# A change to a kernel

A Trainium2 kernel in Tile. Each change is traced through the code before it is run; then its result is given, and at the end why.

## The inputs

From the reference program:

~~~python
D_MODEL = 1024
BATCH = 1
SEQ = 256
DEPTH = 1
CONV_DIM = 512
CONV_GROUPS = 8
CONV_K = 3
HGRN_HEADS = 4
HGRN_DK = 128
HGRN_DV = 128
HGRN_FDIM = HGRN_HEADS * HGRN_DK
HGRN_VDIM = HGRN_HEADS * HGRN_DV
CHUNK = 32
N_BRANCH = 2
IN_COL_SIZES = (CONV_DIM, CONV_DIM, CONV_DIM,
                HGRN_FDIM, HGRN_FDIM, HGRN_FDIM, HGRN_VDIM, HGRN_VDIM,
                D_MODEL, D_MODEL)
IN_COLS = 3 * CONV_DIM + 3 * HGRN_FDIM + 2 * HGRN_VDIM + N_BRANCH * D_MODEL
N_EXPERTS = 32
TOP_K = 4
D_FF = D_MODEL
SWIGLU_ALPHA = 1.702
SWIGLU_LIMIT = 7.0
MOE_BLOCK = 256
DN_ALPHA = (2.0 * DEPTH) ** 0.25
DN_BETA = (8.0 * DEPTH) ** -0.25
LN_EPS = 1e-5
RMS_EPS = 1e-6
kernel_name = "hybrid_conv_hgrn2_moe_deepnorm_encoder"
_drawn_inputs = setup_inputs
def setup_inputs(seed: int = 0) -> dict:
    key = jax.random.key(seed)
    ks = jax.random.split(key, 20)
    f32 = jnp.float32
    def nrm(k, shape, s):
        return jax.random.normal(k, shape, f32) * s
    return {
        "x": nrm(ks[0], (BATCH, SEQ, D_MODEL), 1.0),
        "w_in": nrm(ks[1], (DEPTH, D_MODEL, IN_COLS), D_MODEL ** -0.5),
        "conv_w": nrm(ks[2], (DEPTH, CONV_K, CONV_DIM), CONV_K ** -0.5),
        "p_a": nrm(ks[3], (DEPTH, CONV_DIM, D_MODEL), CONV_DIM ** -0.5),
        "hgrn_lb_logits": nrm(ks[4], (2, DEPTH + 1, HGRN_FDIM), 0.3),
        "hgrn_norm_w": 1.0 + nrm(ks[5], (DEPTH, HGRN_VDIM), 0.02),
        "p_b": nrm(ks[6], (DEPTH, HGRN_VDIM, D_MODEL), HGRN_VDIM ** -0.5),
        "w_o": nrm(ks[7], (DEPTH, D_MODEL, D_MODEL), D_MODEL ** -0.5 * DN_BETA),
        "ln1_g": 1.0 + nrm(ks[8], (DEPTH, D_MODEL), 0.02),
        "ln1_b": nrm(ks[9], (DEPTH, D_MODEL), 0.02),
        "w_router": nrm(ks[10], (DEPTH, D_MODEL, N_EXPERTS), D_MODEL ** -0.5),
        "b_router": nrm(ks[11], (DEPTH, N_EXPERTS), 0.01),
        "w1": nrm(ks[12], (DEPTH, N_EXPERTS, D_MODEL, 2 * D_FF), D_MODEL ** -0.5),
        "b1": nrm(ks[13], (DEPTH, N_EXPERTS, 2 * D_FF), 0.01),
        "w2": nrm(ks[14], (DEPTH, N_EXPERTS, D_FF, D_MODEL), D_FF ** -0.5 * DN_BETA),
        "b2": nrm(ks[15], (DEPTH, N_EXPERTS, D_MODEL), 0.01),
        "ln2_g": 1.0 + nrm(ks[16], (DEPTH, D_MODEL), 0.02),
        "ln2_b": nrm(ks[17], (DEPTH, D_MODEL), 0.02),
    }
def setup_inputs(seed=0):
    import zlib
    import numpy as np
    out = dict(_drawn_inputs(seed))
    spreads = {}
    factors = {'hgrn_lb_logits': 5.659,
     'hgrn_norm_w': 8.0,
     'b_router': 3.28,
     'b1': 8.0,
     'b2': 8.0,
     'ln2_g': 2.857,
     'ln2_b': 2.874}
    for name, (base, spread) in spreads.items():
        noise = np.random.default_rng([zlib.crc32(name.encode()), seed]).standard_normal(out[name].shape)
        drawn = base * np.exp(spread * noise) if base else spread * noise
        out[name] = __import__('jax').numpy.asarray(drawn.astype(out[name].dtype))
    for name, factor in factors.items():
        out[name] = (out[name] * factor).astype(out[name].dtype)
    return out
~~~

## The kernel

This version passes the check below. Parts that the changes do not touch are left out, as marked.

~~~python
from contextlib import ExitStack
import concourse.bass as bass
import concourse.tile as tile
from concourse import mybir
from concourse._compat import with_exitstack
from concourse.bass import ds
from concourse.masks import make_identity
F32 = mybir.dt.float32
BF16 = mybir.dt.bfloat16
I32 = mybir.dt.int32
U32 = mybir.dt.uint32
F32R = mybir.dt.float32r
AF = mybir.ActivationFunctionType
OP = mybir.AluOpType
AX = mybir.AxisListType
P = 128
T = 256
NT = T // P
DM = 1024
NK = DM // P
NH = 4
CH = 32
NCH = T // CH
NE = 32
TOPK = 4
DFF = 1024
CAP = 64
OFF = 1024.0
NA, NB, NC_, ND = 4, 9, 4, 4
DN_ALPHA = 2.0 ** 0.25
LIMIT = 7.0
SW_ALPHA = 1.702
LN_EPS = 1e-5
RMS_EPS = 1e-6
@with_exitstack
def encoder(ctx: ExitStack, tc: tile.TileContext, x, w_in, conv_w, p_a, lbl, norm_w, p_b, w_o, ln1_g, ln1_b,
# ... lines 37 to 42 left out
    mm = nc.tensor.matmul
    H2 = 2 * P
    const = ctx.enter_context(tc.tile_pool(name="const", bufs=1))
    psum = ctx.enter_context(tc.tile_pool(name="psum", bufs=4, space=bass.MemoryType.PSUM))
    chunks_a = ctx.enter_context(tc.tile_pool(name="chunks_a", bufs=NA, side="right"))
    mix_ctx = ExitStack()
    m1 = mix_ctx.enter_context(tc.tile_pool(name="operands", bufs=1))
    sp = mix_ctx.enter_context(tc.tile_pool(name="split", bufs=3))
    m2_ctx = ExitStack()
    mp = m2_ctx.enter_context(tc.tile_pool(name="mixer", bufs=1))
    rt = ctx.enter_context(tc.tile_pool(name="routing", bufs=1, side="right"))
    chunks_b = ctx.enter_context(tc.tile_pool(name="chunks_b", bufs=NB, side="right"))
    chunks_c = ctx.enter_context(tc.tile_pool(name="chunks_c", bufs=NC_, side="right"))
    def bank(tag, name):
        return psum.tile([P, 512], F32, name=name, tag=tag)
    def rows_chunk(src, k, pool=chunks_a, cuts=1):
        ck = pool.tile([P, 2048], F32, name="ck")
        if k == 1:
            nc.sync.dma_start(ck, src)
            return ck
        v, src = ck.rearrange("p (k f) -> p k f", k=k), src.rearrange("(k p) f -> p k f", p=P)
        for i in range(cuts):
            ks = slice(i * k // cuts, (i + 1) * k // cuts)
            nc.sync.dma_start(v[:, ks], src[:, ks])
        return v
    xs = const.tile([P, NT, DM], F32, name="xs")
    nc.sync.dma_start(xs[:, 0, :], x[0:P, :])
    nc.sync.dma_start(xs[:, 1, :], x[P:T, :])
    xh = m1.tile([P, NK, T], F32R, name="xh", tag="xh")
    xl = m1.tile([P, NK, T], F32R, name="xl", tag="xl")
    yah = m1.tile([P, 4, T], F32R, name="yah", tag="yah")
    yal = m1.tile([P, 4, T], F32R, name="yal", tag="yal")
    ybh = m1.tile([P, 4, T], F32R, name="ybh", tag="ybh")
    ybl = m1.tile([P, 4, T], F32R, name="ybl", tag="ybl")
    NR = 64
    rows = mp.tile([NR, P], F32, name="rows")
    def load_rows():
        nc.sync.dma_start(rows[0:16, :], lbl.rearrange("a l (h d) -> (a l h) d", d=P))
        nc.sync.dma_start(rows[16:28, :], conv_w.rearrange("k (j d) -> (k j) d", d=P))
        nc.sync.dma_start(rows[28:32, :], norm_w.rearrange("a (h d) -> (a h) d", d=P))
        nc.sync.dma_start(rows[32:40, :], ln1_g.rearrange("a (k d) -> (a k) d", d=P))
        nc.sync.dma_start(rows[40:48, :], ln1_b.rearrange("a (k d) -> (a k) d", d=P))
        nc.sync.dma_start(rows[48:56, :], ln2_g.rearrange("a (k d) -> (a k) d", d=P))
        nc.sync.dma_start(rows[56:64, :], ln2_b.rearrange("a (k d) -> (a k) d", d=P))
    ident = const.tile([P, P], F32, name="ident")
    make_identity(nc, ident)
    mhalf = const.tile([P, 2], F32, name="mhalf")
    nc.vector.memset(mhalf, -0.5)
    seg = mp.tile([P, 2 * T], F32, name="seg")
    nc.vector.memset(seg, 1.0)
    nc.vector.memset(seg.rearrange("p (c t) -> p c t", t=CH)[:, :, 0:1], 0.0)
    smask_f = mp.tile([P, 2, NT, CH], F32, name="smask_f")
    nc.vector.memset(smask_f, 1.0)
    for c4 in range(4):
# ... lines 97 to 101 left out
    smask = mp.tile([P, 2, NT, CH], U32, name="smask")
    nc.vector.tensor_copy(smask, smask_f)
    tri = const.tile([P, P], BF16, name="tri")
# ... lines 105 to 109 left out
    ones_sq = const.tile([P, P], BF16, name="ones_sq")
    nc.vector.memset(ones_sq, 1.0)
    iota_e = const.tile([P, NE], F32, name="iota_e")
    nc.gpsimd.iota(iota_e, pattern=[[1, NE]], base=0, channel_multiplier=0, allow_small_or_imprecise_dtypes=True)
    iota_s = const.tile([P, CAP], F32, name="iota_s")
    nc.gpsimd.iota(iota_s, pattern=[[1, CAP]], base=-int(OFF), channel_multiplier=0,
                   allow_small_or_imprecise_dtypes=True)
    ones_row = const.tile([1, P], F32, name="ones_row")
    nc.vector.memset(ones_row, 1.0)
    stack = const.tile([P, NE], F32, name="stack")
# ... lines 120 to 122 left out
    sel = const.tile([96, NE], BF16, name="sel")
    nc.vector.tensor_copy(sel, stack[0:96, :])
    cols = const.tile([P, NR], F32, name="cols")
    lg4 = cols[:, 0:16].rearrange("p (a l h) -> p a l h", a=2, l=2)
    taps = cols[:, 16:28].rearrange("p (k j) -> p k j", k=3)
    nw = cols[:, 28:32]
    g1c, b1c, g2c, b2c = cols[:, 32:40], cols[:, 40:48], cols[:, 48:56], cols[:, 56:64]
    lb = mp.tile([P, 2, NH], F32, name="lb")
    oml = mp.tile([P, 2, NH], F32, name="oml")
    def constants():
        cp = bank("b", "cp")
        nc.tensor.transpose(cp[:, 0:NR], rows, ident[0:NR, 0:NR])
        yield
        nc.vector.tensor_copy(cols, cp[:, 0:NR])
        lmax = mp.tile([P, 2, NH], F32, name="lmax")
        nc.vector.tensor_max(lmax, lg4[:, :, 0], lg4[:, :, 1])
        lex = mp.tile([P, 2, 2, NH], F32, name="lex")
        for l in range(2):
            nc.vector.tensor_sub(lex[:, :, l], lg4[:, :, l], lmax)
        nc.scalar.activation(lex, lex, AF.Exp)
        yield
        lsum = mp.tile([P, 2, NH], F32, name="lsum")
        nc.vector.tensor_add(lsum, lex[:, :, 0], lex[:, :, 1])
        nc.vector.reciprocal(lsum, lsum)
        nc.vector.tensor_mul(lb, lex[:, :, 0], lsum)
        nc.vector.tensor_scalar(oml, lb, -1.0, 1.0, op0=OP.mult, op1=OP.add)
        yield
    def mm3(dst, pairs, start, stop):
        todo = [(st[a], mv[b]) for a, b in ((0, 0), (0, 1), (1, 0)) for st, mv in pairs]
        for i, (st, mv) in enumerate(todo):
            mm(dst, st, mv, start=start and i == 0, stop=stop and i == len(todo) - 1, skip_group_check=True)
    def two_parts(hi, lo, src, eng):
        nc.scalar.copy(hi, src)
        eng.tensor_tensor(lo, src, hi, op=OP.subtract)
    assert (NB, NC_) == (9, 4)
    hold_c = [chunks_c.tile([P, 2048], F32, name="ck") for _ in range(NC_)]
    cc = hold_c[0][:, 0:512].rearrange("p (i t) -> p i t", i=2)
    z = hold_c[0][:, 512:1028].rearrange("p (i t) -> p i t", i=2)
    dgs = hold_c[0][:, 1028:1540].rearrange("p (i n e) -> p i n e", i=2, n=NT)
    qT, gwT = (hold_c[1][:, i * 1024:(i + 1) * 1024].rearrange("p (h t) -> p h t", h=NH) for i in range(2))
    sg = [hold_c[2 + q // 2][:, q % 2 * 1024:(q % 2 + 1) * 1024].rearrange("p (i n t) -> p i n t", i=2, n=2)
          for q in range(4)]
    hold = [chunks_b.tile([P, 2048], F32, name="ck") for _ in range(NB)]
    half_of = lambda n, i: hold[n][:, i * 1024:(i + 1) * 1024]
    dirs = lambda n, i: half_of(n, i).rearrange("p (d h t) -> p d h t", d=2, h=2)
    xx0, sig1, omf, qt, kt, kd, sig0, lf = [dirs(*n) for n in ((0, 0), (0, 1), (1, 0), (3, 0), (3, 1), (4, 0), (8, 0),
                                                              (8, 1))]
    sig, xxs = [sig0, sig1], [xx0, sig0]
    dec = half_of(1, 1).rearrange("p (d t) -> p d t", d=2)
    kns = half_of(4, 1).rearrange("p (i d n e) -> p i d n e", i=2, d=2, n=NT)
    vm = hold[5].rearrange("p (n h c e) -> p n h c e", n=NT, h=2, c=4)
    Ss = [hold[6 + i].rearrange("p (d c e) -> p d c e", d=2, c=NCH) for i in range(2)]
    vs = rt.tile([P, 2, NT, 2, P], F32, name="v", tag="xg")
    cfs = rt.tile([P, 2, 2, NT, CH], F32, name="cf", tag="oneh", bufs=2)
    ybs = [rt.tile([P, NT, P], F32, name="yb", tag=t, bufs=n) for t, n in (("oneh", 2), ("oh", 1))]
    nc.gpsimd.memset(vm, 0.0)
    nc.gpsimd.memset(dgs, 0.0)
    mxh = mxl = None
    op_, held = [], []
    steps, loads, loaded = [], [], []
    later, tasks, parts, last_use = [], [], {}, {}
    def add_load(load):
        loads.append(load)
        return len(loads) - 1
    def add_step(ck, view, shape, products, after=None, tiles=None):
        last_use[ck] = len(steps)
        steps.append((ck, view, shape, products, after, tiles))
    def load_on(n):
        while len(loaded) < len(loads) and (len(loaded) < NA or last_use[len(loaded) - NA] < n):
            loaded.append(loads[len(loaded)]())
    def split(n):
        ck, view, shape, _, _, tiles = steps[n]
        src = view(loaded[ck])
        if tiles:
            hi, lo = tiles()
        else:
            hi = sp.tile([P] + shape, F32R, name="hi")
            lo = sp.tile([P] + shape, F32R, name="lo")
        nc.scalar.copy(hi, src)
        (nc.gpsimd if n % 4 == 3 and n < 56 else nc.vector).tensor_tensor(lo, src, hi, op=OP.subtract)
        parts[n] = (hi, lo)
    ahead, PF = [], [26, 31, 32, 35, 36, 38, 39, 40, 42, 47, 47, 53, 58, 58]
    pools = {"a": chunks_a, "b": chunks_b, "c": chunks_c}
    ring = "b" * NB + "c" * NC_ + "a" * NA + "d" * ND
    turn = [0]
    def slot():
        turn[0] += 1
        return pools[ring[(turn[0] - 1) % len(ring)]]
    def load_w1_part(e, k):
        return rows_chunk(w1[e, k * P:(k + 1) * P, :], 1, slot())
    def load_w2_part(e, q):
        return rows_chunk(w2[e, 2 * q * P:(2 * q + 2) * P, :], 2, slot())
    def load_ahead():
        e, j = divmod(len(ahead), NK + 4)
        ahead.append(load_w1_part(e, j) if j < NK else load_w2_part(e, j - NK))
    def run(first, last):
        for n in range(first, last):
            if n + 2 < len(steps):
# ... lines 221 to 236 left out
    def project(c0, after, natural=False):
        state = {}
        def half(h):
            def products(w, i):
                if h == 0 and i == 0:
                    state["ps"] = bank("a", "pj").rearrange("p (i f) -> p i f", i=2)
                pv = state["ps"]
                s = slice(i * P, (i + 1) * P)
                if natural:
                    pairs = [((xh[:, k, s], xl[:, k, s]), (w[0][:, k - 4 * h, :], w[1][:, k - 4 * h, :]))
                             for k in range(4 * h, 4 * h + 4)]
                else:
                    pairs = [((w[0][:, k - 4 * h, s], w[1][:, k - 4 * h, s]), (xh[:, k, :], xl[:, k, :]))
                             for k in range(4 * h, 4 * h + 4)]
                mm3(pv[:, i, :], pairs, h == 0 and i == 0, h == 1)
            return products
        ck = add_load(lambda: rows_chunk(w_in[:, c0:c0 + H2], NK, cuts=2 if c0 == 1536 else 1))
# ... lines 254 to 256 left out
    def got_q(p):
        def f(ps):
            hs = slice(2 * p, 2 * p + 2)
            nc.scalar.activation(qT[:, hs, :], ps, AF.Sigmoid)
            later.append(lambda: nc.vector.tensor_mul(qT[:, hs, :], qT[:, hs, :], ps))
        return f
    def got_f(p, d):
        def f(ps):
            nc.scalar.activation(sig[p][:, d], ps, AF.Sigmoid)
        return f
    def got_i(p):
        def f(ps):
            nc.vector.tensor_copy(vs[:, p], ps.rearrange("p n (h e) -> p n h e", h=2))
        return f
    def factors(p):
        s = sig[p]
        for d in range(2):
            for h2 in range(2):
                h = 2 * p + h2
                nc.vector.tensor_scalar(s[:, d, h2], s[:, d, h2], oml[:, d, h:h + 1], lb[:, d, h:h + 1], op0=OP.mult,
                                        op1=OP.add)
        yield
        yield
        nc.scalar.activation(lf, s, AF.Ln)
        nc.gpsimd.tensor_scalar(omf, s, -1.0, 1.0, op0=OP.mult, op1=OP.add)
        yield
        yield
        lff = lf.rearrange("p d h t -> p d (h t)")
        nc.vector.tensor_tensor_scan(dec[:, 0, :], seg, lff[:, 0, :], 0.0, op0=OP.mult, op1=OP.add)
        nc.vector.tensor_tensor_scan(dec[:, 1, ::-1], seg, lff[:, 1, ::-1], 0.0, op0=OP.mult, op1=OP.add)
        yield
        yield
        p0, nchk = dec.ap[0], 2 * NCH
        b4 = dec.rearrange("p d (c t) -> p d c t", t=CH)
        bref = bass.AP(tensor=dec.tensor, offset=dec.offset + CH // 2 - 1, ap=[p0, [2 * T + 1, 2], [CH, nchk], [0, CH]])
        blast = bass.AP(tensor=dec.tensor, offset=dec.offset + CH - 1, ap=[p0, [2 * T - CH + 1, 2], [CH, nchk], [0, CH]])
        flat = lambda z: z.rearrange("p d h t -> p (d h t)")
        four = lambda z: z.rearrange("p d h (c t) -> p d (h c) t", t=CH)
        xx = xxs[p]
        nc.vector.tensor_tensor(four(xx), b4, bref, op=OP.subtract)
        nc.gpsimd.tensor_tensor(four(kd), blast, b4, op=OP.subtract)
        yield
        yield
        qb = qT[:, None, 2 * p:2 * p + 2, :].to_broadcast([P, 2, 2, T])
        nc.scalar.activation(flat(qt), flat(xx), AF.Exp)
        yield
        nc.scalar.activation(flat(kt), flat(xx), AF.Exp, scale=-1.0)
        nc.vector.tensor_mul(qt, qt, qb)
        yield
        nc.scalar.activation(flat(kd), flat(kd), AF.Exp)
        nc.vector.tensor_mul(kt, kt, omf)
        yield
        nc.scalar.activation(flat(lf), dec.rearrange("p d t -> p (d t)"), AF.Exp)
        nc.gpsimd.tensor_tensor(kd, kd, omf, op=OP.mult)
        yield
        nc.gpsimd.tensor_tensor(xx, lf, qb, op=OP.mult)
        for c4 in range(4):
            r = slice(c4 * CH, (c4 + 1) * CH)
            nc.vector.tensor_copy(vm[r, :, :, c4, :], vs[r, p])
        yield
    def head(h):
        p, h2 = h // 2, h % 2
        v, qp, eb, dg, kn, S, yb = vs[:, p], xxs[p], lf, dgs[:, h2], kns[:, h2], Ss[h2], ybs[h2]
        sc = bank("b", "sc")[:, 0:2 * NT * CH].rearrange("p (d n t) -> p d n t", d=2, n=NT)
        for d in range(2):
            for tt in range(NT):
# ... lines 323 to 332 left out
        yield
        nc.scalar.copy(kn, kv4)
        nc.vector.copy_predicated(cf, smask, sc)
        for c4 in range(4):
            r = slice(c4 * CH, (c4 + 1) * CH)
            nc.vector.tensor_add(dg[r, :, r], cf[r, 0], cf[r, 1])
        yield
        for i in range(2):
            kvp = []
            for d in range(2):
                tt = i if d == 0 else 1 - i
                kvp.append(bank("b", "kvp").rearrange("p (c e) -> p c e", c=4))
                mm(kvp[d], kn[:, d, tt, :], vm[:, tt, h2, :, :], start=True, stop=True)
            yield
            for n in range(4 * i, min(4 * i + 4, NCH - 1)):
                for d in range(2):
                    step = 1 if d == 0 else -1
                    c = (0 if d == 0 else NCH - 1) + step * n
                    if n == 0:
                        nc.vector.tensor_copy(S[:, d, c + step, :], kvp[d][:, c % 4, :])
                    else:
                        last = c * CH + (CH - 1 if d == 0 else 0)
                        nc.vector.scalar_tensor_tensor(S[:, d, c + step, :], S[:, d, c, :],
                                                       eb[:, d, h2, last:last + 1], kvp[d][:, c % 4, :], op0=OP.mult,
                                                       op1=OP.add)
            yield
        o = bank("b", "o")[:, 0:NT * P].rearrange("p (n e) -> p n e", n=NT)
        for tt in range(NT):
            mm(o[:, tt, :], dg[:, tt, :], v[:, tt, h2, :], start=True, stop=False, skip_group_check=True)
            todo = [(d, tt * 4 + c4) for d in range(2) for c4 in range(4)
                    if (d, tt * 4 + c4) not in ((0, 0), (1, NCH - 1))]
            for d, c in todo:
                c4 = c % 4
# ... lines 366 to 368 left out
        ss = mp.tile([P, NT], F32, name="ss", bufs=2)
        for tt in range(NT):
            nc.scalar.activation(yb[:, tt, :], o[:, tt, :], AF.Square, accum_out=ss[:, tt:tt + 1])
        yield
        nc.vector.tensor_scalar(ss, ss, 1.0 / P, RMS_EPS, op0=OP.mult, op1=OP.add)
        rs = mp.tile([P, NT], F32, name="rs", bufs=2)
        nc.gpsimd.tensor_tensor(rs, ss, mhalf[:, 0:NT], op=OP.pow)
        yield
        for tt in range(NT):
            nc.vector.tensor_scalar(yb[:, tt, :], o[:, tt, :], rs[:, tt:tt + 1], None, op0=OP.mult)
        yield
        tp = bank("b", "ytp")
        for tt in range(NT):
            nc.tensor.transpose(tp[:, tt * P:(tt + 1) * P], yb[:, tt, :], ident)
        yield
        yt = yb.rearrange("p n e -> p (n e)")
        nc.vector.tensor_mul(yt, tp[:, 0:T], gwT[:, h, :])
        yield
        two_parts(ybh[:, h, :], ybl[:, h, :], yt, nc.gpsimd)
    def got_c(p):
        def f(ps):
            nc.scalar.copy(cc, ps)
            nc.gpsimd.memset(z[:, :, 0:1], 0.0)
            nc.gpsimd.memset(z[:, :, T + 1:T + 2], 0.0)
        return f
    def got_h(p):
        def f(ps):
            nc.vector.tensor_mul(z[:, :, 1:T + 1], cc, ps)
            def conv():
                for i in range(2):
                    j = 2 * p + i
                    nc.vector.tensor_scalar(cc[:, i], z[:, i, 0:T], taps[:, 0, j:j + 1], None, op0=OP.mult)
                    for n in (1, 2):
                        nc.vector.scalar_tensor_tensor(cc[:, i], z[:, i, n:n + T], taps[:, n, j:j + 1], cc[:, i],
                                                       op0=OP.mult, op1=OP.add)
            later.append(conv)
        return f
    def got_b(p):
        def f(ps):
            nc.vector.tensor_mul(cc, cc, ps)
            later.append(lambda: two_parts(yah[:, 2 * p:2 * p + 2, :], yal[:, 2 * p:2 * p + 2, :], cc, nc.gpsimd))
        return f
    def got_g(p):
        def f(ps):
            hs = slice(2 * p, 2 * p + 2)
            nc.scalar.activation(gwT[:, hs, :], ps, AF.Sigmoid)
            def silu():
                for i in range(2):
                    h = 2 * p + i
                    nc.vector.scalar_tensor_tensor(gwT[:, h, :], gwT[:, h, :], nw[:, h:h + 1], ps[:, i, :],
                                                   op0=OP.mult, op1=OP.mult)
            later.append(silu)
        return f
    def got_gate(q, i):
        return lambda ps: nc.scalar.activation(sg[q][:, i], ps, AF.Sigmoid)
    wr = const.tile([P, NK, NE], F32, name="wr")
    br_col = mp.tile([NE, 1], F32, name="br_col")
    bsp = const.tile([96, 2 * DM], BF16, name="bsp")
    rrow = const.tile([P, 2, NE], F32, name="rrow")
    def load_small():
        nc.sync.dma_start(wr, w_r.rearrange("(k p) e -> p k e", p=P))
        nc.sync.dma_start(br_col, b_r.rearrange("a e -> e a"))
        yield
    def biases():
        def load(src):
            bf = half_of(2, len(bfs) % 2)[0:96]
            for r in range(3):
                nc.sync.dma_start(bf[r * NE:(r + 1) * NE, :], src)
            return bf
        bfs = []
        for i in range(2):
            bfs.append(load(b1[:, i * DM:(i + 1) * DM]))
        yield
        for i in range(2):
            bf, dst = bfs[i], bsp[:, i * DM:(i + 1) * DM]
            nc.scalar.copy(dst, bf)
            yield
            for n in (2 * NE, NE):
                nc.gpsimd.tensor_tensor(bf[0:n], bf[0:n], dst[0:n], op=OP.subtract)
                yield
                nc.scalar.copy(dst[0:n], bf[0:n])
            yield
    def router_constants():
        gb = cols[:, 32:48].rearrange("p (i k) -> p k i", i=2)
        pe_ = bank("b", "pe_")
        for k in range(NK):
            g = slice(k % 4 * NE, (k % 4 + 1) * NE)
            mm(pe_[g, 0:2], wr[:, k, :], gb[:, k, :], start=k < 4, stop=k >= 4)
        yield
        nc.vector.tensor_tensor(wr, wr, g1c[:, :, None].to_broadcast([P, NK, NE]), op=OP.mult)
        rcol = mp.tile([P, 2], F32, name="rcol")
        nc.vector.tensor_copy(rcol, pe_[:, 0:2])
        nc.vector.tensor_add(rcol[0:NE, 1:2], rcol[0:NE, 1:2], br_col)
        yield
        pr_ = bank("b", "pr_")
        for i in range(2):
            mm(pr_[:, i * NE:(i + 1) * NE], rcol[:, 1 - i:2 - i].to_broadcast([P, P]), stack, start=True, stop=True)
        yield
        nc.vector.tensor_copy(rrow, pr_[:, 0:2 * NE].rearrange("p (i e) -> p i e", i=2))
        yield
    def branch(q, i):
# ... lines 470 to 473 left out
        def products(wp, jj):
            if jj == 0:
                state["ps"] = bank("a", "ab").rearrange("p (i t) -> p i t", i=2)
            s = slice(jj * P, (jj + 1) * P)
            mm3(state["ps"][:, jj, :], [((wp[0][:, k, s], wp[1][:, k, s]), (yh[:, k, :], yl[:, k, :]))
                                        for k in range(4)], jj == 0, True)
        def after():
            nc.vector.tensor_mul(sg[q][:, i], sg[q][:, i], state["ps"])
            if i:
                nc.vector.tensor_tensor(sg[q][:, 0], sg[q][:, 0], sg[q][:, 1], op=OP.add)
                two_parts(mxh[:, 2 * q:2 * q + 2, :], mxl[:, 2 * q:2 * q + 2, :], sg[q][:, 0], nc.vector)
        add_step(branch_ck[i], lambda ck: ck[:, :, (q % 2) * H2:(q % 2 + 1) * H2], [4, H2], products, after)
    branch_ck = {}
    def out_step(k):
        if k % 2 == 0:
            branch_ck["o"] = add_load(lambda: rows_chunk(w_o[k * P:(k + 2) * P, :], 2))
        def products(w, tt):
            if k >= 4:
                if tt:
                    held.append((k, w))
                return
            if k == 0 and tt == 0:
                op_.extend([bank("b", f"op{n}{i}") for i in range(2)] for n in range(NT))
            for i in range(2):
                c, s = slice(i * 512, (i + 1) * 512), slice(tt * P, (tt + 1) * P)
                mm3(op_[tt][i], [((mxh[:, k, s], mxl[:, k, s]), (w[0][:, c], w[1][:, c]))], k == 0, False)
        tiles = None
        if k >= 6:
            tags = ("yah", "yal") if k == 6 else ("ybh", "ybl")
            tiles = lambda: [m1.tile([P, 1024], F32R, name=f"wo{k}{i}", tag=t) for i, t in enumerate(tags)]
        add_step(branch_ck["o"], lambda ck: ck[:, k % 2, :], [1024], products, None, tiles)
# ... lines 505 to 526 left out
    for k in range(NK):
        out_step(k)
    tasks += [[0.5, constants(), 1], [3, load_small(), 2], [7, factors(0), 1], [13.5, head(0), 1],
              [14.5, head(1), 1], [20.5, factors(1), 1], [28, head(2), 1], [29, head(3), 1], [8, biases(), 4],
              [44, router_constants(), 2]]
    ENG = {mybir.EngineType.SP, mybir.EngineType.PE, mybir.EngineType.Activation, mybir.EngineType.DVE,
           mybir.EngineType.Pool}
    with tc.manual_schedule(engines=ENG):
        loaded.append(loads[0]())
        load_rows()
        load_on(0)
        tps = [bank("ab"[kk % 2], "tp").rearrange("p (k t) -> p k t", k=2) for kk in range(NK // 2)]
        for tt in range(NT):
            for k in range(NK):
                nc.tensor.transpose(tps[k // 2][:, k % 2, tt * P:(tt + 1) * P], xs[:, tt, k * P:(k + 1) * P], ident)
        for kk in range(NK // 2):
            two_parts(xh[:, 2 * kk:2 * kk + 2, :], xl[:, 2 * kk:2 * kk + 2, :], tps[kk], nc.vector)
            if kk == 1:
                split(0)
        split(1)
        run(0, n_in)
        mxh = m1.tile([P, NK, T], F32R, name="mxh", tag="xh")
        mxl = m1.tile([P, NK, T], F32R, name="mxl", tag="xl")
# ... lines 550 to 553 left out
    def wo_part(tt, i, part):
        c, s = slice(i * 512, (i + 1) * 512), slice(tt * P, (tt + 1) * P)
        for k, w in part:
            mm3(op_[tt][i], [((mxh[:, k, s], mxl[:, k, s]), (w[0][:, c], w[1][:, c]))], False, k == NK - 1)
    def moe_tile(n):
        shape, dt, bufs = {"g": ([P, 512], F32, 1), "s": ([P, 512], F32, 1), "a": ([P, 512], F32, 1),
                           "aT": ([P, 4, P], F32, 1), "gT": ([P, 2, NT, P], F32, 1),
                           "ys0": ([P, 512], F32, 1), "ys1": ([P, 512], F32, 1),
                           "gated": ([P, NT, 3, CAP], F32, 1), "xg": ([P, NK, 2 * CAP], F32, 1),
                           "oneh": ([P, NT, 2, CAP], F32, 2)}[n]
        return (rt if n in ("xg", "oneh") else ep).tile(shape, dt, name=n, tag=n, bufs=bufs)
    def swiglu(gl, ln):
        g, s, a = moe_tile("g"), moe_tile("s"), moe_tile("a")
        nc.vector.tensor_scalar(g, gl, LIMIT, None, op0=OP.min)
        nc.scalar.activation(s, g, AF.Sigmoid, scale=SW_ALPHA)
        nc.vector.tensor_tensor(g, g, s, op=OP.mult)
        nc.vector.tensor_scalar(a, ln, LIMIT, -LIMIT, op0=OP.min, op1=OP.max)
        nc.vector.scalar_tensor_tensor(a, a, 1.0, g, op0=OP.add, op1=OP.mult)
        return a
    def bias_mm(dst, e, lo, n=512, start=True, **kw):
        mm(dst, sel[:, e:e + 1].to_broadcast([96, CAP]), bsp[:, lo:lo + n], start=start, stop=False, **kw)
    def first_layer(e, xg, c1, aT=None):
        e2 = e % 2
        hb = [bank("a", f"hb{i}") for i in range(2)]
# ... lines 578 to 597 left out
    def norm_factors(stats, tag):
        nf = rt.tile([P, 4], F32, name=f"nf{tag}")
        mu, var, ve, rs = (nf[:, i:i + 1] for i in range(4))
        nc.vector.bn_aggr(nf[:, 0:2], stats)
        nc.vector.tensor_scalar(ve, var, LN_EPS, None, op0=OP.add)
        nc.gpsimd.tensor_tensor(rs, ve, mhalf[:, 0:1], op=OP.pow)
        return mu, rs
    zn = xs
    msk = rt.tile([P, NT, NE], BF16, name="msk")
    mx = rt.tile([P, NT, 8], F32, name="mx")
    oh = rt.tile([P, NT * TOPK, NE], F32, name="oh", tag="oh")
    pos = const.tile([P, NT, NE], F32, name="pos")
    oneh0 = moe_tile("oneh")
    g0 = [None, None]
    def gather0(tt, ks=range(NK)):
        for k in ks:
            if tt == 0 and k % 4 == 0:
                g0[k // 4] = bank("b", f"g0{k}")
            mm(g0[k // 4][:, k % 4 * P:(k % 4 + 1) * P], zn[:, tt, k * P:(k + 1) * P],
               oneh0[:, tt].rearrange("p e s -> p (e s)"), start=tt == 0 and k % 4 == 0, stop=tt == 1,
               skip_group_check=True)
    def route(tt):
        hT = rt.tile([P, NK, P], F32, name="hT", tag="xg")
        st = rt.tile([P, 2, 6], F32, name=f"st1{tt}")
        for i in range(2):
# ... lines 623 to 625 left out
            if i:
                mu, rs = norm_factors(st, f"1{tt}")
                nm = rt.tile([P, 2], F32, name=f"nm{tt}")
# ... lines 629 to 642 left out
        r4 = rt.tile([P, P], F32, name="r4")
# ... lines 644 to 647 left out
        mm(lp, r4, stack, start=True, stop=True)
        lg = rt.tile([P, NE], F32, name="lg")
# ... lines 650 to 654 left out
        ix = rt.tile([P, 8], U32, name="ix")
        nc.vector.max(mx[:, tt, :], lg)
        nc.vector.max_index(ix, mx[:, tt, :], lg)
        ixf = rt.tile([P, TOPK], F32, name="ixf")
# ... lines 659 to 673 left out
    with tc.manual_schedule(engines={mybir.EngineType.PE, mybir.EngineType.DVE}):
# ... lines 675 to 703 left out
        gather0(1)
    def gathered(gp, xg, kk):
        for k4 in range(4):
            k = 4 * kk + k4
            src = gp[:, k4 * P:(k4 + 1) * P]
            if kk:
                nc.scalar.activation(xg[:, k, :], src, AF.Identity, bias=b1c[:, k:k + 1], scale=g1c[:, k:k + 1])
            else:
                nc.vector.tensor_scalar(xg[:, k, :], src, g1c[:, k:k + 1], b1c[:, k:k + 1], op0=OP.mult, op1=OP.add)
    mix_ctx.close()
    ep = ctx.enter_context(tc.tile_pool(name="experts", bufs=1, reuse_waits="tile"))
    pools["d"] = ctx.enter_context(tc.tile_pool(name="chunks_d", bufs=ND, side="right", reuse_waits="tile"))
    acc = ep.tile([P, NT, DM], F32, name="acc")
    for kk in range(2):
        gathered(g0[kk], xg0, kk)
    nxt = (oneh0, xg0)
    gt = const.tile([P, NT, NE], F32, name="gt")
    gov = const.tile([P, NT, NE], F32, name="gov")
    over_i = const.tile([1, 1], I32, name="over_i")
    def gates():
        e4 = rt.tile([P, NT, TOPK], F32, name="e4")
        nc.vector.tensor_tensor(e4, mx[:, :, 0:TOPK], mx[:, :, 0:1].to_broadcast([P, NT, TOPK]), op=OP.subtract)
        nc.scalar.activation(e4, e4, AF.Exp)
        s4 = rt.tile([P, NT], F32, name="s4")
# ... lines 728 to 735 left out
        for tt in range(NT):
            mm(cnt[0:1, 0:NE], ones_sq[:, 0:1], msk[:, tt, :], start=tt == 0, stop=tt == NT - 1)
        over = rt.tile([1, 2], F32, name="over")
# ... lines 739 to 741 left out
    def load_w1(e):
        return [load_w1_part(e, k) if i >= n_ahead else ahead[i] for k, i in ((k, e * 12 + k) for k in range(NK))]
    def load_w2(e):
        return [load_w2_part(e, q) if i >= n_ahead else ahead[i] for q, i in ((q, e * 12 + NK + q) for q in range(4))]
    n_ahead = len(ahead)
    def row_b(cols_, half):
        ps = bank("b", "row_b")
        for k4 in range(4):
            k = half * 4 + k4
            mm(ps[:, k4 * P:(k4 + 1) * P], cols_[:, k:k + 1].to_broadcast([P, P]), ident, start=True, stop=True)
        return ps
    def places(g):
        es = slice(2 * g, 2 * g + 2)
        oneh = moe_tile("oneh")
        nc.vector.tensor_tensor(oneh, iota_s[:, None, None, :].to_broadcast([P, NT, 2, CAP]),
                                pos[:, :, es, None].to_broadcast([P, NT, 2, CAP]), op=OP.is_equal)
        return oneh
    def gather(oneh):
        xg = moe_tile("xg")
        for kk in range(2):
            gp = bank("a", "gthp")
            for k4 in range(4):
                k = 4 * kk + k4
                for tt in range(NT):
                    mm(gp[:, k4 * P:(k4 + 1) * P], zn[:, tt, k * P:(k + 1) * P],
                       oneh[:, tt].rearrange("p e s -> p (e s)"), start=tt == 0, stop=tt == NT - 1)
            gathered(gp, xg, kk)
        return xg
    def weighted(g, oneh):
        es = slice(2 * g, 2 * g + 2)
        gated = moe_tile("gated")
        nc.vector.tensor_tensor(gated[:, :, 0:2], oneh, gt[:, :, es, None].to_broadcast([P, NT, 2, CAP]), op=OP.mult)
        nc.vector.tensor_copy(gated[:, :, 2], gated[:, :, 0])
        return gated
    def scatter_weights(gated):
        tp = bank("b", "gtp").rearrange("p (o n t) -> p o n t", o=2, n=NT)
        for tt in range(NT):
            for o in range(2):
                nc.tensor.transpose(tp[:, o, tt, :], gated[:, tt, o:o + 2].rearrange("p e s -> p (e s)"), ident)
        gT = moe_tile("gT")
        nc.scalar.copy(gT, tp)
        return gT
    def second_layer(e, y, aT, c2, kts=range(NK)):
        for kt in kts:
            hh, j = kt // 4, kt % 4
            for half in range(2):
                ct = half ^ (e % 2)
                mm(y[half][ct * 64:(ct + 1) * 64, :], aT[:, j, hh * 64:(hh + 1) * 64],
                   c2[kt // 2][:, kt % 2, half * 512:(half + 1) * 512], start=kt == 0, stop=kt == NK - 1)
    def outputs(y):
        ys = [moe_tile("ys0"), moe_tile("ys1")]
        for half in range(2):
            nc.scalar.copy(ys[half], y[half])
        return ys
    def combine(g, ys, gT, part):
        for tt, half in [(tt, half) for tt in range(NT) for half in range(2)][part]:
            cb = bank("b", "cb")
            mm(cb, gT[:, half, tt, :], ys[half], start=True, stop=True)
            s = slice(half * 512, (half + 1) * 512)
            if g == 0:
                nc.vector.tensor_copy(acc[:, tt, s], cb)
            else:
                nc.vector.tensor_add(acc[:, tt, s], acc[:, tt, s], cb)
    b2r = ep.tile([NE, DM], F32, name="b2r")
    nc.scalar.dma_start(b2r, b2)
    gmT = ep.tile([NE, T], F32, name="gmT")
    def gates_across():
        gm = rt.tile([P, NT, NE], F32, name="gm", tag="r4")
        nc.vector.tensor_sub(gm, gt, gov)
        tp = bank("b", "gmtp")
        for tt in range(NT):
            nc.tensor.transpose(tp[0:NE, tt * P:(tt + 1) * P], gm[:, tt, :], ident)
        nc.vector.tensor_copy(gmT, tp[0:NE, 0:T])
    def residual(i):
        s = slice(i * 512, (i + 1) * 512)
        g_b, b_b = row_b(g1c, i), row_b(b1c, i)
        for tt in range(NT):
            t = moe_tile("sa"[tt])
            nc.vector.tensor_tensor(t, zn[:, tt, s], g_b, op=OP.mult)
            nc.vector.tensor_tensor(t, t, b_b, op=OP.add)
            nc.vector.scalar_tensor_tensor(acc[:, tt, s], t, DN_ALPHA, acc[:, tt, s], op0=OP.mult, op1=OP.add)
        for tt in range(NT):
            bb = bank("b", "bb")
            mm(bb, gmT[:, tt * P:(tt + 1) * P], b2r[:, s], start=True, stop=True)
            nc.vector.tensor_add(acc[:, tt, s], acc[:, tt, s], bb)
    LAST = NE // 2 - 1
    before = None
# ... lines 829 to 860 left out
    CW = (128,) * 4
    c2b = []
    src = w2[eb_].rearrange("(k p) (h f) -> p k h f", p=P, h=2)
    lo = 0
    for cw in CW:
        nk = 2048 // (2 * cw)
        views = []
        for k0 in range(0, NK, nk):
            assert ring[turn[0] % len(ring)] != "a"
            ck = slot().tile([P, 2048], F32, name="ck").rearrange("p (k h f) -> p k h f", k=nk, h=2)
# ... lines 871 to 877 left out
    gb2, ys = (slot().tile([P, 2048], F32, name="ck").rearrange("p (i f) -> p i f", i=2) for _ in range(2))
# ... lines 879 to 883 left out
        for _ in range(3):
# ... lines 885 to 901 left out
    with tc.If(more > 0):
        with tc.For_i(0, NE, 1) as e:
            gcol = ep.tile([P, NT, 1], F32, name="gcol")
            nc.vector.tensor_copy(gcol, gov[:, :, ds(e, 1)])
            def bias(src, lo, dst):
                r = ep.tile([1, 512], F32, name="br", tag="g")
                nc.sync.dma_start(r, src[ds(e, 1), lo:lo + 512])
                mm(dst, ones_row, r, start=True, stop=False)
            for tt in range(NT):
                hT2 = rt.tile([P, NK, P], F32, name="hT2", tag="xg")
                for kk in range(2):
                    tp = bank("a", "rhtp")
                    for k4 in range(4):
                        k = kk * 4 + k4
                        nc.tensor.transpose(tp[:, k4 * P:(k4 + 1) * P], zn[:, tt, k * P:(k + 1) * P], ident)
                    gathered(tp, hT2, kk)
                hb = [bank("a", f"rb{i}") for i in range(4)]
                for i in range(4):
                    bias(b1, i * 512, hb[i])
                for k in range(NK):
                    ck = rows_chunk(w1[ds(e, 1), k * P:(k + 1) * P, :].rearrange("a p f -> (a p) f"), 1)
                    for i in range(4):
                        mm(hb[i], hT2[:, k, :], ck[:, i * 512:(i + 1) * 512], start=False, stop=k == NK - 1)
                aT2 = rt.tile([P, NK, P], F32, name="aT2", tag="xg")
# ... lines 926 to 944 left out
    st2 = [ep.tile([P, 8, 6], F32, name=f"st2{tt}") for tt in range(NT)]
    def last_layer(c, kts):
        cs = pieces[c]
        for half in range(2):
            h = slice((1 - half) * 64, (2 - half) * 64)
            if kts[0] == 0:
                yb[c].append(bank("b", "yb")[:, 0:CW[c]])
        for kt in kts:
            for half in range(2):
                h = slice((1 - half) * 64, (2 - half) * 64)
                mm(yb[c][half][h, :], aTb[:, kt % 4, kt // 4 * 64:(kt // 4 + 1) * 64], c2b[c][kt][:, half, :],
                   start=kt == 0, stop=kt == NK - 1)
    def last_rows(c):
        nc.scalar.copy(ys[64:P, 0, pieces[c]], yb[c][0][64:P, :])
        nc.vector.tensor_copy(ys[0:64, 1, pieces[c]], yb[c][1][0:64, :])
    def last_combine(c):
        cs, final = pieces[c], c == len(CW) - 1
        for tt in range(NT):
# ... lines 963 to 978 left out
    def last_sum():
        for tt in range(NT):
            cb = bank("a", "cbc").rearrange("p (h f) -> p h f", h=2)[:, :, 0:CW[-1]]
            for half in range(2):
                mm(cb[:, half, :], ident, halves[tt][:, half, pieces[-1]], start=half == 0, stop=False,
                   skip_group_check=True)
            cbs.append(cb)
    yb, cbs = [[] for _ in CW], []
    halves = [acc[:, tt, :].rearrange("p (h f) -> p h f", h=2) for tt in range(NT)]
    def first_pass(tt, s):
        nc.vector.scalar_tensor_tensor(o[tt][:, s], o[tt][:, s], nf[:, 0, tt:tt + 1], gb2[:, 0, s], op0=OP.subtract,
                                       op1=OP.mult)
    def second_pass(tt, s):
        nc.vector.scalar_tensor_tensor(o[tt][:, s], o[tt][:, s], nf[:, 3, tt:tt + 1], gb2[:, 1, s], op0=OP.mult,
                                       op1=OP.add)
        nc.sync.dma_start(out[tt * P:(tt + 1) * P, s], o[tt][:, s])
    with tc.manual_schedule(engines=ENG):
# ... lines 996 to 1006 left out
        nf = ep.tile([P, 4, NT], F32, name="nf2")
        for tt in range(NT):
# ... lines 1009 to 1011 left out
        SP_ = 576
# ... lines 1013 to 1016 left out
        nc.scalar.activation(n, n, AF.Identity, bias=nf[:, 2, 1:2], scale=nf[:, 3, 1:2])
# ... lines 1018 to 1024 left out
_INS = ["x", "w_in", "conv_w", "p_a", "hgrn_lb_logits", "hgrn_norm_w", "p_b", "w_o", "ln1_g", "ln1_b",
        "w_router", "b_router", "w1", "b1", "w2", "b2", "ln2_g", "ln2_b"]
_OUTS = [((1, 256, 1024), "float32")]
def kernel(**inputs):
# ... lines 1029 to 1035 left out
    for name in _INS:
        a = _np.ascontiguousarray(inputs[name])
        arrays[f"in_{name}_dram"] = a
        args.append(nc.dram_tensor(f"in_{name}_dram", a.shape, _mybir.dt.from_np(a.dtype), kind="ExternalInput").ap())
    for i, (shape, dtype) in enumerate(_OUTS):
        dt = _mybir.dt.from_np(_np.dtype(dtype))
        args.append(nc.dram_tensor(f"out_{i}_dram", shape, dt, kind="ExternalOutput").ap())
# ... lines 1043 to 1048 left out
~~~

## The check

Each version is built for the chip and then run in the instruction-level simulator with its race detector on. The run must end, and the outputs must be finite and agree with the reference within bounds. A version can fail by a data race, a semaphore race, a deadlock, NaN or inf, wrong values, a read of memory that it has not written, or a refusal by the build. The simulator fills memory that was never written with NaN and refuses most reads of bytes that still belong to an earlier tile. Tile gives a tile its slot at its first write; tiles of one tag take their slots in the order in which the code first writes them, while other ready work may be reordered; a deadlock over slots is found when the kernel is built.

## Change 1, to the kernel above

~~~diff
--- before.py
+++ after.py
@@ -54,7 +54,7 @@
     chunks_b = ctx.enter_context(tc.tile_pool(name="chunks_b", bufs=NB, side="right"))
     chunks_c = ctx.enter_context(tc.tile_pool(name="chunks_c", bufs=NC_, side="right"))
     def bank(tag, name):
-        return psum.tile([P, 512], F32, name=name, tag=tag)
+        return psum.tile([P, 512], F32, name=name, tag=tag, bufs={"a": 3, "b": 5}[tag])
     def rows_chunk(src, k, pool=chunks_a, cuts=1):
         ck = pool.tile([P, 2048], F32, name="ck")
         if k == 1:
@@ -129,6 +129,7 @@
     g1c, b1c, g2c, b2c = cols[:, 32:40], cols[:, 40:48], cols[:, 48:56], cols[:, 56:64]
     lb = mp.tile([P, 2, NH], F32, name="lb")
     oml = mp.tile([P, 2, NH], F32, name="oml")
+    noml = mp.tile([P, 2, NH], F32, name="noml")
     def constants():
         cp = bank("b", "cp")
         nc.tensor.transpose(cp[:, 0:NR], rows, ident[0:NR, 0:NR])
@@ -146,14 +147,15 @@
         nc.vector.reciprocal(lsum, lsum)
         nc.vector.tensor_mul(lb, lex[:, :, 0], lsum)
         nc.vector.tensor_scalar(oml, lb, -1.0, 1.0, op0=OP.mult, op1=OP.add)
+        nc.vector.tensor_scalar(noml, oml, -1.0, None, op0=OP.mult)
         yield
     def mm3(dst, pairs, start, stop):
         todo = [(st[a], mv[b]) for a, b in ((0, 0), (0, 1), (1, 0)) for st, mv in pairs]
         for i, (st, mv) in enumerate(todo):
             mm(dst, st, mv, start=start and i == 0, stop=stop and i == len(todo) - 1, skip_group_check=True)
-    def two_parts(hi, lo, src, eng):
+    def two_parts(hi, lo, src):
         nc.scalar.copy(hi, src)
-        eng.tensor_tensor(lo, src, hi, op=OP.subtract)
+        nc.vector.tensor_tensor(lo, src, hi, op=OP.subtract)
     assert (NB, NC_) == (9, 4)
     hold_c = [chunks_c.tile([P, 2048], F32, name="ck") for _ in range(NC_)]
     cc = hold_c[0][:, 0:512].rearrange("p (i t) -> p i t", i=2)
@@ -170,12 +172,10 @@
     sig, xxs = [sig0, sig1], [xx0, sig0]
     dec = half_of(1, 1).rearrange("p (d t) -> p d t", d=2)
     kns = half_of(4, 1).rearrange("p (i d n e) -> p i d n e", i=2, d=2, n=NT)
-    vm = hold[5].rearrange("p (n h c e) -> p n h c e", n=NT, h=2, c=4)
     Ss = [hold[6 + i].rearrange("p (d c e) -> p d c e", d=2, c=NCH) for i in range(2)]
     vs = rt.tile([P, 2, NT, 2, P], F32, name="v", tag="xg")
     cfs = rt.tile([P, 2, 2, NT, CH], F32, name="cf", tag="oneh", bufs=2)
     ybs = [rt.tile([P, NT, P], F32, name="yb", tag=t, bufs=n) for t, n in (("oneh", 2), ("oh", 1))]
-    nc.gpsimd.memset(vm, 0.0)
     nc.gpsimd.memset(dgs, 0.0)
     mxh = mxl = None
     op_, held = [], []
@@ -199,7 +199,7 @@
             hi = sp.tile([P] + shape, F32R, name="hi")
             lo = sp.tile([P] + shape, F32R, name="lo")
         nc.scalar.copy(hi, src)
-        (nc.gpsimd if n % 4 == 3 and n < 56 else nc.vector).tensor_tensor(lo, src, hi, op=OP.subtract)
+        nc.vector.tensor_tensor(lo, src, hi, op=OP.subtract)
         parts[n] = (hi, lo)
     ahead, PF = [], [26, 31, 32, 35, 36, 38, 39, 40, 42, 47, 47, 53, 58, 58]
     pools = {"a": chunks_a, "b": chunks_b, "c": chunks_c}
@@ -266,24 +266,26 @@
         return f
     def got_i(p):
         def f(ps):
-            nc.vector.tensor_copy(vs[:, p], ps.rearrange("p n (h e) -> p n h e", h=2))
+            nc.scalar.copy(vs[:, p], ps.rearrange("p n (h e) -> p n h e", h=2))
         return f
     def factors(p):
         s = sig[p]
         for d in range(2):
             for h2 in range(2):
                 h = 2 * p + h2
-                nc.vector.tensor_scalar(s[:, d, h2], s[:, d, h2], oml[:, d, h:h + 1], lb[:, d, h:h + 1], op0=OP.mult,
-                                        op1=OP.add)
-        yield
-        yield
-        nc.scalar.activation(lf, s, AF.Ln)
-        nc.gpsimd.tensor_scalar(omf, s, -1.0, 1.0, op0=OP.mult, op1=OP.add)
+                nc.scalar.activation(lf[:, d, h2], s[:, d, h2], AF.Ln, bias=lb[:, d, h:h + 1],
+                                     scale=oml[:, d, h:h + 1])
         yield
         yield
         lff = lf.rearrange("p d h t -> p d (h t)")
         nc.vector.tensor_tensor_scan(dec[:, 0, :], seg, lff[:, 0, :], 0.0, op0=OP.mult, op1=OP.add)
+        yield
         nc.vector.tensor_tensor_scan(dec[:, 1, ::-1], seg, lff[:, 1, ::-1], 0.0, op0=OP.mult, op1=OP.add)
+        for d in range(2):
+            for h2 in range(2):
+                h = 2 * p + h2
+                nc.scalar.activation(omf[:, d, h2], s[:, d, h2], AF.Identity, bias=oml[:, d, h:h + 1],
+                                     scale=noml[:, d, h:h + 1])
         yield
         yield
         p0, nchk = dec.ap[0], 2 * NCH
@@ -294,8 +296,8 @@
         four = lambda z: z.rearrange("p d h (c t) -> p d (h c) t", t=CH)
         xx = xxs[p]
         nc.vector.tensor_tensor(four(xx), b4, bref, op=OP.subtract)
-        nc.gpsimd.tensor_tensor(four(kd), blast, b4, op=OP.subtract)
-        yield
+        yield
+        nc.vector.tensor_tensor(four(kd), blast, b4, op=OP.subtract)
         yield
         qb = qT[:, None, 2 * p:2 * p + 2, :].to_broadcast([P, 2, 2, T])
         nc.scalar.activation(flat(qt), flat(xx), AF.Exp)
@@ -307,12 +309,9 @@
         nc.vector.tensor_mul(kt, kt, omf)
         yield
         nc.scalar.activation(flat(lf), dec.rearrange("p d t -> p (d t)"), AF.Exp)
-        nc.gpsimd.tensor_tensor(kd, kd, omf, op=OP.mult)
-        yield
-        nc.gpsimd.tensor_tensor(xx, lf, qb, op=OP.mult)
-        for c4 in range(4):
-            r = slice(c4 * CH, (c4 + 1) * CH)
-            nc.vector.tensor_copy(vm[r, :, :, c4, :], vs[r, p])
+        nc.vector.tensor_mul(kd, kd, omf)
+        yield
+        nc.vector.tensor_mul(xx, lf, qb)
         yield
     def head(h):
         p, h2 = h // 2, h % 2
@@ -337,24 +336,26 @@
             r = slice(c4 * CH, (c4 + 1) * CH)
             nc.vector.tensor_add(dg[r, :, r], cf[r, 0], cf[r, 1])
         yield
+        kvp = [bank("b", "kvp").rearrange("p (n d e) -> p n d e", n=NT, d=2) for _ in range(4)]
+        for tt in range(NT):
+            for d in range(2):
+                for c4 in range(4):
+                    r = slice(c4 * CH, (c4 + 1) * CH)
+                    mm(kvp[c4][:, tt, d, :], kn[r, d, tt, :], v[r, tt, h2, :], start=True, stop=True,
+                       skip_group_check=True)
+        yield
         for i in range(2):
-            kvp = []
-            for d in range(2):
-                tt = i if d == 0 else 1 - i
-                kvp.append(bank("b", "kvp").rearrange("p (c e) -> p c e", c=4))
-                mm(kvp[d], kn[:, d, tt, :], vm[:, tt, h2, :, :], start=True, stop=True)
-            yield
             for n in range(4 * i, min(4 * i + 4, NCH - 1)):
                 for d in range(2):
                     step = 1 if d == 0 else -1
                     c = (0 if d == 0 else NCH - 1) + step * n
+                    kv = kvp[c % 4][:, c // 4, d, :]
                     if n == 0:
-                        nc.vector.tensor_copy(S[:, d, c + step, :], kvp[d][:, c % 4, :])
+                        nc.scalar.copy(S[:, d, c + step, :], kv)
                     else:
                         last = c * CH + (CH - 1 if d == 0 else 0)
                         nc.vector.scalar_tensor_tensor(S[:, d, c + step, :], S[:, d, c, :],
-                                                       eb[:, d, h2, last:last + 1], kvp[d][:, c % 4, :], op0=OP.mult,
-                                                       op1=OP.add)
+                                                       eb[:, d, h2, last:last + 1], kv, op0=OP.mult, op1=OP.add)
             yield
         o = bank("b", "o")[:, 0:NT * P].rearrange("p (n e) -> p n e", n=NT)
         for tt in range(NT):
@@ -375,7 +376,7 @@
         nc.gpsimd.tensor_tensor(rs, ss, mhalf[:, 0:NT], op=OP.pow)
         yield
         for tt in range(NT):
-            nc.vector.tensor_scalar(yb[:, tt, :], o[:, tt, :], rs[:, tt:tt + 1], None, op0=OP.mult)
+            nc.scalar.activation(yb[:, tt, :], o[:, tt, :], AF.Copy, scale=rs[:, tt:tt + 1])
         yield
         tp = bank("b", "ytp")
         for tt in range(NT):
@@ -384,7 +385,7 @@
         yt = yb.rearrange("p n e -> p (n e)")
         nc.vector.tensor_mul(yt, tp[:, 0:T], gwT[:, h, :])
         yield
-        two_parts(ybh[:, h, :], ybl[:, h, :], yt, nc.gpsimd)
+        two_parts(ybh[:, h, :], ybl[:, h, :], yt)
     def got_c(p):
         def f(ps):
             nc.scalar.copy(cc, ps)
@@ -397,7 +398,7 @@
             def conv():
                 for i in range(2):
                     j = 2 * p + i
-                    nc.vector.tensor_scalar(cc[:, i], z[:, i, 0:T], taps[:, 0, j:j + 1], None, op0=OP.mult)
+                    nc.scalar.activation(cc[:, i], z[:, i, 0:T], AF.Copy, scale=taps[:, 0, j:j + 1])
                     for n in (1, 2):
                         nc.vector.scalar_tensor_tensor(cc[:, i], z[:, i, n:n + T], taps[:, n, j:j + 1], cc[:, i],
                                                        op0=OP.mult, op1=OP.add)
@@ -406,7 +407,7 @@
     def got_b(p):
         def f(ps):
             nc.vector.tensor_mul(cc, cc, ps)
-            later.append(lambda: two_parts(yah[:, 2 * p:2 * p + 2, :], yal[:, 2 * p:2 * p + 2, :], cc, nc.gpsimd))
+            later.append(lambda: two_parts(yah[:, 2 * p:2 * p + 2, :], yal[:, 2 * p:2 * p + 2, :], cc))
         return f
     def got_g(p):
         def f(ps):
@@ -444,7 +445,7 @@
             nc.scalar.copy(dst, bf)
             yield
             for n in (2 * NE, NE):
-                nc.gpsimd.tensor_tensor(bf[0:n], bf[0:n], dst[0:n], op=OP.subtract)
+                nc.vector.tensor_tensor(bf[0:n], bf[0:n], dst[0:n], op=OP.subtract)
                 yield
                 nc.scalar.copy(dst[0:n], bf[0:n])
             yield
@@ -481,7 +482,7 @@
             nc.vector.tensor_mul(sg[q][:, i], sg[q][:, i], state["ps"])
             if i:
                 nc.vector.tensor_tensor(sg[q][:, 0], sg[q][:, 0], sg[q][:, 1], op=OP.add)
-                two_parts(mxh[:, 2 * q:2 * q + 2, :], mxl[:, 2 * q:2 * q + 2, :], sg[q][:, 0], nc.vector)
+                two_parts(mxh[:, 2 * q:2 * q + 2, :], mxl[:, 2 * q:2 * q + 2, :], sg[q][:, 0])
         add_step(branch_ck[i], lambda ck: ck[:, :, (q % 2) * H2:(q % 2 + 1) * H2], [4, H2], products, after)
     branch_ck = {}
     def out_step(k):
@@ -527,7 +528,7 @@
     for k in range(NK):
         out_step(k)
     tasks += [[0.5, constants(), 1], [3, load_small(), 2], [7, factors(0), 1], [13.5, head(0), 1],
-              [14.5, head(1), 1], [20.5, factors(1), 1], [28, head(2), 1], [29, head(3), 1], [8, biases(), 4],
+              [16, head(1), 1], [20.5, factors(1), 1], [28, head(2), 1], [30.5, head(3), 1], [8, biases(), 4],
               [44, router_constants(), 2]]
     ENG = {mybir.EngineType.SP, mybir.EngineType.PE, mybir.EngineType.Activation, mybir.EngineType.DVE,
            mybir.EngineType.Pool}
@@ -540,7 +541,7 @@
             for k in range(NK):
                 nc.tensor.transpose(tps[k // 2][:, k % 2, tt * P:(tt + 1) * P], xs[:, tt, k * P:(k + 1) * P], ident)
         for kk in range(NK // 2):
-            two_parts(xh[:, 2 * kk:2 * kk + 2, :], xl[:, 2 * kk:2 * kk + 2, :], tps[kk], nc.vector)
+            two_parts(xh[:, 2 * kk:2 * kk + 2, :], xl[:, 2 * kk:2 * kk + 2, :], tps[kk])
             if kk == 1:
                 split(0)
         split(1)
~~~

### Trace

1. Hunks in order:
- `bank`: PSUM tag "a" gets 3 buffers and tag "b" 5. Both had 4.
- `noml`: new [P,2,NH] tile in `mp`, written in `constants`.
- `two_parts`, `split`, `biases`: the subtract moves from Pool to DVE.
- `vm` and its memset go, so `hold[5]` is never written.
- `got_i`: copy to `vs` moves to ACT.
- `factors`: Ln takes scale `oml` and bias `lb`; `omf` comes from Identity; Pool work moves to DVE.
- `head`: four `kvp` banks with 32-row matmuls; the first S copy and the `o` scaling move to ACT.
- `conv`: first tap on ACT. `head(1)` starts at 16, `head(3)` at 30.5.

2. PSUM total. One `bank` is [P,512] F32, 2 KiB, one bank. 3 + 5 = 8 banks, exactly what the chip has per the Trainium skill's PSUM page. Space fits. What remains is whether each user of a tag keeps within its new count.

3. Arithmetic of `factors`. Old f = sig·oml + lb, then Ln(f), and omf = 1 − f. New Ln(oml·sig + lb) is the same. New omf = oml − oml·sig = 1 − lb − oml·sig, equal since oml = 1 − lb. `noml` is written after `oml` in `constants`, which starts at 0.5, while `factors(0)` starts at 7. `sig` now stays the raw sigmoid. For p=1, `xx` is `sig0`, while `s` is `sig1`, so `omf` does not read an overwritten source. Closed.

4. `head` products. Does `kvp[c4][:, tt, d, :]` hold the old values? Old `vm` was block-diagonal, so block c4 summed only rows 32·c4 to 32·c4+31. New operands `kn[r, d, tt, :]` and `v[r, tt, h2, :]` take those rows directly. First trip c4=0: rows 0–31; last c4=3: rows 96–127; both operands start on the same partition. Reader: d=0, n=0, c=0 takes `kvp[0][:, 0, 0]`; d=1, n=0, c=7 takes `kvp[3][:, 1, 1]`; middle d=0, n=4, c=4 takes `kvp[0][:, 1, 0]`. These match.

5. Do two row tiles share a bank there? The Trainium skill's PSUM page says different row tiles must not write one bank at once. Bank index is c4, which is the row tile, so each row tile has its own bank. Four `start=True` writes per bank use disjoint columns and are single-matmul groups; a start clears bits and not data. Closed.

6. Tag "b" in heads. Do two heads exceed 5? `kvp` takes 4 from the products to the end of the i=1 trip. The task clock is in `run`, left out, and part of `head` is also left out, so no exact live count can be formed. The 2.5-step shift of `head(1)` and `head(3)` moves the two heads further apart. Left open, not used for the verdict.

7. `hold[5]` without a write. Slots are taken at first write, so this tile takes none and the first prefetch into `chunks_b` finds a spare slot. No printed line reads `hold[5]`. Closed on those lines.

8. Engine moves. ACT reads PSUM and SBUF, and writes `vs`, `yb`, `cc`, S in SBUF. Scales `rs[:, tt:tt+1]` and `taps[:, 0, j:j+1]` are per-partition pointers, which ACTIVATE takes. DVE subtracts in `biases` start at partition 0 on both inputs. DVE `tensor_mul(xx, lf, qb)` has both inputs in SBUF from partition 0. Tile orders the new ACT–DVE pairs.

9. Tag "a", now 3, printed users. `project` takes one per chunk, `branch` one. The starting `tps` alternate: two "a", two "b". `gather` takes one at a time beside `hb` of `first_layer`, two; partly left out, but at most three at once on the printed lines. `last_sum` takes one `cbc` per tt, two in all.

10. The overflow path, inside `with tc.If(more > 0)` and `tc.For_i`: `hb = [bank("a", f"rb{i}") for i in range(4)]`. All four share tag "a", since the tag is passed explicitly and the name differs only as a label. Are all four live together? `for i in range(4): bias(b1, i * 512, hb[i])` writes `hb[0]` to `hb[3]` with `start=True, stop=False`. Then for k = 0 to 7, `for i in range(4): mm(hb[i], ..., start=False, stop=k == NK - 1)` adds to every one. First trip: `rb0`, `rb1`, `rb2` take the three slots (if the `rhtp` tiles before have released theirs); the bias product for `rb3` needs a fourth.

11. Can any of the three be freed before `rb3` is written? `rb0` is still written at k=7. Suppose the scheduler puts its products ahead of the `rb3` bias. Each k needs a `rows_chunk` from `chunks_a`, which has NA = 4 buffers. Chunk k is also read by `mm(hb[3], hT2[:, k, :], ck[:, 1536:2048], ...)`, so it is not released until `rb3` has been used. Chunks k=0 to 3 fill the pool, k=4 needs one back, and that waits for `rb3`. `rb0` therefore cannot reach k=7, and its release also follows any reader of the finished sums. So `rb3` waits for `rb0`..`rb2`, and they wait for `rb3`. No reordering breaks this.

12. Does the run-time condition avoid it? The `If` body is scheduled when the kernel is built whether or not `more` is positive, and slots are assigned then. No hunk touches this block: it still asks for four, which the old 4 buffers held exactly.

13. Weighing. The arithmetic, row tiles and operand rules close. The head interleaving is open. The certain fault is the four live `rb` tiles in a tag cut to three, met at build on every schedule, before any values are computed. The forecast is a deadlock over PSUM slots.

Verdict before the run: it deadlocks (chance of passing: 4 in 100).

### Result

The version deadlocked.

~~~text
DeadlockException: Deadlock detected!
Tile rb3_6687 (needed by I-6699, InstMatmult from kernel.py::910) is waiting for a slot of tag 'a' of pool 'psum' (bufs=3); all of that tag's slots are held by rb0_6684, rb1_6685, rb2_6686.
Tile ck_6724 (needed by I-6725, InstDMACopy from kernel.py::61) is waiting for a slot of tag 'ck' (without tag= or offset=, a tile's tag is its name) of pool 'chunks_a' (bufs=4); all of that tag's slots are held by ck_6700, ck_6706, ck_6712, ck_6718.
If the tiles on a line above must be live at the same time, raise bufs= for their tag or give some of them another tag.
  line 1044, in kernel: with _tile.TileContext(nc) as tc:
~~~

## Trying a fix

Steps 10 and 11 found it: `rb3_6687` waits for tag "a" (bufs=3), held by `rb0_6684`, `rb1_6685`, `rb2_6686`; `ck_6724` is step 11's fifth chunk. `rb3` needs a slot outside "a"; tag "b" gained one, so the 3/5 split stays.

~~~diff
--- before.py
+++ after.py
@@ -917,5 +917,5 @@
                         nc.tensor.transpose(tp[:, k4 * P:(k4 + 1) * P], zn[:, tt, k * P:(k + 1) * P], ident)
                     gathered(tp, hT2, kk)
-                hb = [bank("a", f"rb{i}") for i in range(4)]
+                hb = [bank("aaab"[i], f"rb{i}") for i in range(4)]
                 for i in range(4):
                     bias(b1, i * 512, hb[i])
~~~

Three sums fill tag "a" and `rb3` takes one of five "b" slots, so all four biases can start and the weight chunks can be released. Four "b" slots remain, the old count, and the PSUM total stays at 8 banks. The block's tail and part of `last_combine` are left out: a further need for "a" there, or wrong values in the changed heads, could still surface. Passing is likely. Chance of passing: 84 in 100.

The patched version passed the check.

The pass confirms that three `rb` tiles in "a" and one in "b" can be placed, in this build and simulator; the patched version was not run on a chip. It does not show whether `more` was positive, so the loop's sums may be untested. The patch cures the fault and keeps the 3/5 split, giving up one "b" slot while `rb3` lives. On the printed lines, moving another `rb` would also do.

## Why change 1 failed

A tile keeps its slot until its last use, so tiles of one tag that accumulate together across one loop need as many slots as there are tiles, unless some of them can finish before the others start. Here none can: the fifth weight chunk waits for a slot of `chunks_a`, and each of the four chunks held there still has a product into `rb3` to come. Before the change `bufs=4` gave tag "a" exactly the four that `hb` asks for, with none to spare.

On a chip. The build stops while the instructions are being ordered, so no program exists and nothing reaches a chip.

The trace in hindsight. The forecast was right, and step 10 decided it, with step 11 giving the second wait and step 12 placing the failure in the build whatever the value of `more`. The doubt left open in step 6, whether the heads fit in five tag "b" banks, is settled for the build and the simulator: the patched version passed with the heads as the change left them. Steps 6 and 9 leaned partly on left-out lines of `run`, `head` and `first_layer`. Step 6 has a wrong number: `head(1)` moves from 14.5 to 16 and `head(3)` from 29 to 30.5, a shift of 1.5 each, and 2.5 is the new distance between `head(0)` and `head(1)` and between `head(2)` and `head(3)`. The verdict did not rest on it.

To carry over. When a change lowers the buffers of a tag, list every user of that tag, rarely run branches included, and count the tiles that must be live at the same time against the new number.
